# A change to a kernel

A Trainium2 kernel in raw Bass. Each change is traced through the code before it is run; then its result is given, and at the end why.

## The inputs

From the reference program:

~~~python
D_MODEL = 1024
BATCH = 1
SEQ = 256
DEPTH = 1
PLE_DIM = 256
N_DIFF_HEADS = 8
DIFF_HEAD_DIM = 64
DIFF_V_DIM = 2 * DIFF_HEAD_DIM
N_RET_HEADS = 4
RET_KEY_DIM = 128
RET_VAL_DIM = 2 * RET_KEY_DIM
D_FF = 4 * D_MODEL
Q_BLOCK = 128
RET_CHUNK = 128
EPS = 1e-6
DIFF_QK_W = N_DIFF_HEADS * 2 * DIFF_HEAD_DIM
DIFF_V_W = N_DIFF_HEADS * DIFF_V_DIM
RET_QK_W = N_RET_HEADS * RET_KEY_DIM
RET_V_W = N_RET_HEADS * RET_VAL_DIM
IN_SPLITS = (DIFF_QK_W, DIFF_QK_W, DIFF_V_W,
             RET_QK_W, RET_QK_W, RET_V_W, RET_V_W,
             D_MODEL, D_MODEL)
D_IN = sum(IN_SPLITS)
D_MIX = D_MODEL
MLA_HEADS = 8
MLA_NOPE = 64
MLA_ROPE = 32
MLA_V = 64
MLA_Q_RANK = 384
MLA_KV_RANK = 256
ROPE_BASE = 10000.0
MOBA_HEADS = 8
MOBA_HEAD_DIM = 64
MOBA_BLOCK = 256
MOBA_TOPK = 3
D_FF_2 = 2816
FFN_RES = 0.5
NEG_INF = -1e30
IN_SPLITS_2 = (MLA_Q_RANK, MLA_KV_RANK, MLA_ROPE,
             MOBA_HEADS * MOBA_HEAD_DIM, MOBA_HEADS * MOBA_HEAD_DIM, MOBA_HEADS * MOBA_HEAD_DIM)
def setup_inputs(seed=0):
    out = dict(first_inputs(seed))
    for name, value in second_inputs(seed + 1).items():
        if name != "x":
            out[name + "_2"] = value
    return out
def setup_inputs(seed=0):
    import zlib
    import numpy as np
    out = dict(_drawn_inputs(seed))
    spreads = {}
    factors = {'g_mix': 2.747,
     'lam_k1': 4.012,
     'lam_q2': 4.191,
     'g_diff_sub': 6.138,
     'g_ret_sub': 8.0,
     'g_mlp': 3.106,
     'g_ple': 200.0,
     'ffn1_norm_2': 6.52,
     'mix_norm_2': 6.453,
     'mla_q_norm_2': 8.0,
     'mla_kv_norm_2': 8.0,
     'ffn2_norm_2': 7.572,
     'final_norm_2': 20.45}
    for name, (base, spread) in spreads.items():
        noise = np.random.default_rng([zlib.crc32(name.encode()), seed]).standard_normal(out[name].shape)
        drawn = base * np.exp(spread * noise) if base else spread * noise
        out[name] = __import__('jax').numpy.asarray(drawn.astype(out[name].dtype))
    for name, factor in factors.items():
        out[name] = (out[name] * factor).astype(out[name].dtype)
    return out
~~~

## The kernel

This version passes the check below. Parts that the changes do not touch are left out, as marked.

~~~python
import math
from contextlib import ExitStack
import numpy as np
import concourse.bass as bass
from concourse import mybir
P = 128
D, TB, SEQ = 1024, 2, 256
KT = D // P
EPS = 1e-6
BIG = 1e30
RAW_SLOTS, HI_SLOTS = 6, 4
UNIT = 2048
HALF = 512
# ... lines 14 to 16 left out
DH, DHD = 8, 64
# ... lines 18 to 20 left out
IN_CB = 16
# ... lines 22 to 24 left out
MH, NOPE, ROPE, MV = 8, 64, 32, 64
QR, KVR = 384, 256
# ... lines 27 to 30 left out
U0, _n = {}, 0
for _name, _count in UNITS:
    U0[_name] = _n
# ... lines 34 to 38 left out
CB_IN2, CB_UQ, CB_UKV = IN_CB, IN_CB + len(IN2), IN_CB + len(IN2) + 2
# ... lines 40 to 46 left out
def unit_width(u):
# ... lines 48 to 51 left out
    if U0["uq"] <= u < U0["ukv"]:
        return 3 * QR
    return UNIT
def work_batches():
# ... lines 56 to 62 stand in the diff
            order += [("rv", k - 12)]
    order += [("ya", 0, 1)]
    order += [("ya", 1, h) for h in range(2)]
    order += [("yr", tb, h) for tb in range(TB) for h in range(2)]
    order += [("m", tb, h) for tb in range(TB) for h in range(2)]
    order += [("mlp", tb, h) for tb in range(TB) for h in range(2)]
    order += [("p",)]
# ... lines 70 to 76 stand in the diff
            order += [(kind + "v", j)]
    order += [("ffn2", tb, h) for tb in range(TB) for h in range(2)]
    return {name: n for n, name in enumerate(order)}
def score_maps():
    order = [("d", 0, 0), ("d", 0, 1)]
    for k in range(6, IN_CB):
        if k - 5 < DH:
            order += [("d", k - 5, 0), ("d", k - 5, 1)]
        if 11 <= k < 15:
            order += [("r", k - 11)]
    order += [("b", h) for h in range(BH)] + [("l", h) for h in range(MH)]
    return {name: n for n, name in enumerate(order)}
WB, SM = work_batches(), score_maps()
# ... lines 90 to 95 left out
SOFT = {("d", h, c): 2 * h + c for h in range(DH) for c in range(2)}
SOFT.update({("b", h): 2 * DH + h for h in range(BH)})
SOFT.update({("l", h): 2 * DH + BH + h for h in range(MH)})
SPLIT, LOW, _n, _m = {}, {}, 0, 0
for _name in WB:
    if _name[0] in COLUMN:
        SPLIT[_name], LOW[_name] = _n, _m
        _n, _m = _n + BLOCKS, _m + BLOCKS - 1
    elif _name[0] in ("p", "ya", "m", "ff", "f1", "f2", "cq", "ckv"):
        SPLIT[_name] = _n
# ... lines 106 to 112 stand in the diff
    return 2.0 ** (-8.0 * (h + 1) / 8)
def two_blocks(nc, x_d, p_d, g_mix, w_in, lam_q1, lam_k1, lam_q2, lam_k2, g_diff, g_ret, w_bd, w_br, w_out,
               g_mlp, w_ff1, w_ff2, g_ple, w_pg, w_pl, g_fin1, pos_d, g_ffn1, w_g1, w_u1, w_d1, g_mix2,
# ... lines 116 to 121 left out
    def sb(name, shape, dt=f32, where=None):
        size = (2 if dt == bf16 else 4) * int(np.prod(shape[1:]))
# ... lines 124 to 127 left out
        return nc.alloc_sbuf_tensor_at(name, shape, dt, offset=where)
# ... lines 129 to 176 left out
    L, aT0, aT1, bias0, bias1 = lay(named["hB_hi"], ("L", [P, 4, 384]), ("aT0", [P, 384]), ("aT1", [P, 384]),
                                    ("bias0", [P, 384]), ("bias1", [P, 384]))
    decay0, decay1 = lay(named["bias1"] + 4 * 384, ("decay0", [P, 384]), ("decay1", [P, 384]))
    aT, bias, decay, sT = [aT0, aT1], [bias0, bias1], [decay0, decay1], [sT0, sT1]
    fT0, fT1, act_r, act_f, pl_s, sg, pT0, pT1, p_sb, gain_mid, fE0, fE1 = lay(
# ... lines 182 to 188 left out
    (mq_tm, mk_tm, mv, mqT, mkT, cq, ckv, q_tm, k_tm, v_tm, qT, kT, pos_k, posdist, kr) = lay(
        arena, ("mq_tm", [P, TB, 512]), ("mk_tm", [P, TB, 512]), ("mv", [P, TB, 512]), ("mqT", [P, 4, SEQ]),
        ("mkT", [P, 4, SEQ]), ("cq", [P, TB, QR]), ("ckv", [P, TB, KVR + ROPE]),
        ("q_tm", [P, TB, MH, MQ]), ("k_tm", [P, TB, MH, MQ]), ("v_tm", [P, TB, MH, MV]),
        ("qT", [MQ, MH, SEQ]), ("kT", [MQ, MH, SEQ]), ("pos_k", [P, SEQ]), ("posdist", [P, 384]),
        ("kr", [P, TB, ROPE]))
# ... lines 195 to 204 left out
    bank = [ctx.enter_context(nc.psum_tensor(f"bank{i}", [P, HALF], f32)) for i in range(8)]
# ... lines 206 to 209 left out
    work = lambda name: bank[6 + WB[name] % 2]
# ... lines 211 to 213 left out
    def sem(name):
        sems[name] = ctx.enter_context(nc.semaphore(name))
        return sems[name]
# ... lines 217 to 222 left out
    lo_ready = sem("lo_ready")
# ... lines 224 to 236 left out
    work_done = sem("work_done")
    work_out = [sem("work_out0"), sem("work_out1")]
    split_hi = sem("split_hi")
    proj_done, proj_out = sem("proj_done"), sem("proj_out")
# ... lines 241 to 243 left out
    act_turned, turned_hi, turned_lo = sem("act_turned"), sem("turned_hi"), sem("turned_lo")
    up_done, act_ready, up_out = sem("up_done"), sem("act_ready"), sem("up_out")
# ... lines 246 to 252 stand in the diff
    yr_src = sem("yr_src")
    lam_prod, lam_exp = sem("lam_prod"), sem("lam_exp")
    pl_done, pl_out, pg_sig = sem("pl_done"), sem("pl_out"), sem("pg_sig")
    csq, c_src = sem("csq"), sem("c_src")
    pos_ready, ang_ready, trig_ready = sem("pos_ready"), sem("ang_ready"), sem("trig_ready")
    rot_ready, kr_ready = sem("rot_ready"), sem("kr_ready")
# ... lines 259 to 264 stand in the diff
    x_gain, mean_part, mean_ready, scaled = (sem(n) for n in ("x_gain", "mean_part", "mean_ready", "scaled"))
    out_done = sem("out_done")
    def unit_view(buf, n, cols):
        return buf[:, 0:n * cols].rearrange("p (t n) -> p t n", n=cols)
    block = ctx.enter_context(nc.Block())
    @block.sync
    def _(sp):
        def load(u, pieces, turns=0):
            if u >= RAW_SLOTS:
                sp.wait_ge(unit_used, u - RAW_SLOTS + 1 + 12 * turns)
            for dst, w in pieces:
                sp.dma_start(dst, w).then_inc(raw_in[u % RAW_SLOTS], 16)
        def narrow(u, w, kt0, n, c0, cols, turns=0):
# ... lines 278 to 306 left out
        for cb in range(IN_CB):
# ... lines 308 to 329 left out
        def gated(u, w_g, w_u, w_d):
# ... lines 331 to 333 left out
            def step(i, r=0, turns=0):
# ... lines 335 to 345 left out
        for n, (c0, cols) in enumerate(IN2):
# ... lines 347 to 380 left out
    def _(pe):
# ... lines 382 to 387 left out
        def products(outs, h, kt0, n, tb, u, cols, first, last, du=0, t0=0, operand=None):
            if u > 1:
                pe.wait_ge(lo_ready, u + 1 + du)
            for t in range(t0, n):
# ... lines 392 to 395 left out
                elif u < 2:
                    pe.wait_ge(lo_ready, u + 1)
# ... lines 398 to 402 left out
        def work_free(n, dw=0):
            if n >= 2:
                pe.wait_ge(work_out[n % 2], n // 2 + dw)
        def turn(name, blocks, dw=0):
            work_free(WB[name], dw)
            col = 0
            for blk in blocks:
                rows, cols = blk.shape[0], blk.shape[-1]
                mm = pe.transpose(work(name)[0:cols, col:col + rows], blk, ident)
                col += rows
            mm.then_inc(work_done, 1)
        def turned(name, dw=0):
            n = WB[name]
            pe.wait_ge(work_out[n % 2], n // 2 + 1 + dw)
# ... lines 417 to 421 left out
        def turn_rows(name, buf, tb, halves=range(2)):
            for h in halves:
# ... lines 424 to 429 left out
                turn((name, tb, h), [buf[:, tb, (4 * h + j) * P:(4 * h + j + 1) * P] for j in range(4)])
        def src_turn(name, tb):
            turn_rows(name, x if name in X_SUM else src, tb)
        def narrow_block(out, name, u, tb, cols, middle=None):
# ... lines 434 to 450 left out
        def apply_weights(name, a, v, cols):
            b = work(name)
            work_free(WB[name])
# ... lines 454 to 466 stand in the diff
                pe.wait_ge(qk_turned, len(BY_VEC))
            pe.wait_ge(score_out, SM["r", h] - 1)
# ... lines 469 to 472 left out
        def ret_out(h):
            pe.wait_ge(score_out, SM["r", h] + 1)
            pe.wait_ge(proj_out, copies(10))
            apply_weights(("rv", h), sT[h % 2], [vr[:, tb, h * RV:(h + 1) * RV] for tb in range(TB)], RV)
        def mix_turn(tb, half):
            pe.wait_ge(x_in[2 * tb + half], 16)
            turn(("mix", tb, half), [x[:, tb, (4 * half + j) * P:(4 * half + j + 1) * P] for j in range(4)])
        def gain_turn(n):
            pe.transpose(bank[4][:, 32 * n:32 * n + 32], g_rows[n][0:32, :], ident[0:32, 0:32]).then_inc(g_turned, 1)
        def first_products(t0, t1):
            out = proj(0, 0)[:, :]
            for t in range(t0, t1):
# ... lines 485 to 496 left out
                else:
                    pe.wait_ge(lo_ready, 1)
# ... lines 499 to 507 left out
        for cb in range(IN_CB):
            u = U0["in"] + 2 * cb
            if cb >= 2:
                pe.wait_ge(proj_out, copies(cb - 1))
            if cb == 0:
                sums = [[proj(0, tb)[:, :]] for tb in range(TB)]
                pe.wait_ge(x_in[0], 16)
                for n in range(BLOCKS):
                    mm = pe.transpose(first_bank(n), x[:, 0, n * P:(n + 1) * P], ident)
                    if n % 2:
                        mm.then_inc(work_done if n > 1 else first_turned, 1)
# ... lines 519 to 541 left out
                gain_turn(2)
            if cb == 5:
                pe.wait_ge(g_ready, 2)
# ... lines 545 to 551 stand in the diff
                    ret_scores(cb - 11)
                diff_out(cb - 6)
            if cb >= 12:
# ... lines 555 to 563 left out
        def square_product(name, h, u0, operand, before=None, steps=()):
            steps = dict(steps)
            for tb in range(TB):
                acc_free(name, tb)
                for j in range(4):
                    if j % 2 == 0 and operand not in COLUMN:
                        turned((operand, tb, j // 2))
# ... lines 571 to 582 left out
        pe.wait_ge(proj_out, copies(IN_CB))
# ... lines 584 to 589 left out
        def ff_up0(u0, norm):
            out = [up(0, 0)[:, :]]
            products(out, hA, 0, 4, 0, u0, HALF, True, False, operand=norm)
            turn_rows(norm, x, 1, (0,))
            products(out, hA, 4, 2, 0, u0 + 1, HALF, False, False, operand=norm)
# ... lines 595 to 604 stand in the diff
                    if j == 0 and i == 1:
                        acc_free(name, 1)
                    if j == 0 and i > 2:
                        pe.wait_ge(up_out, 2 * steps - 1 + tb + 2 * di)
# ... lines 609 to 615 left out
        turn(("p",), [p_sb[:, tb, k * P:(k + 1) * P] for k in range(2) for tb in range(TB)])
        def relu_up(i):
            u = U0["ff"] + (2 if i == 1 else 4 * (i - 1))
            for j in range(2):
                for tb in range(TB):
                    if j == 0 and i == 1:
                        acc_free("ff", 1)
                    if j == 0 and i > 2:
                        pe.wait_ge(up_out, 2 * (i - 1) + tb + 1)
# ... lines 625 to 628 left out
        def relu_down(i, tb, j):
            pe.wait_ge(f_ready, i + 1)
            if i == j == 0:
                acc_free("ff", tb)
                pe.wait_ge(up_out, 2 + 2 * tb)
# ... lines 634 to 644 left out
        pe.wait_ge(up_out, 2 * (last + 1))
# ... lines 646 to 652 left out
        for tb in range(TB):
# ... lines 654 to 664 left out
        def gated(name, norm, base):
            u, n = U0[name], FF2 // SUB
            ff_up0(u, norm)
            def down(v, i, tb, r=0, first=False, last=False):
                pe.wait_ge(turned_lo, TURNED[name] + i + 1 + 4 * r)
                return products([acc(tb, c)[:, :] for c in range(2)], fT, 2 * (i % 2), 2, tb, v, D, first, last,
                                12 * r)
            def step(i, r=0):
                v = u + 4 + 3 * (i - 2)
                ff_up(name, v, i, base + i, 12 * r, 4 * r)
                for tb in range(TB):
                    if i == 2:
                        acc_free(name, tb)
                        pe.wait_ge(up_out, 2 * base + 2 + 2 * tb)
# ... lines 679 to 692 left out
            else:
                pe.wait_ge(turned_lo, TURNED[name] + n)
                pe.wait_ge(lo_ready, v + 2)
# ... lines 696 to 705 left out
        def head_scores(kind, h):
            if kind == "b":
                half = slice(h % 2 * BD, h % 2 * BD + BD)
                scores(("b", h), mqT[half], mkT[half], h // 2)
            else:
                scores(("l", h), qT, kT, h)
        def pair(kind, j, beside, between=None):
            if between:
                between()
# ... lines 715 to 717 left out
            for h in (2 * j, 2 * j + 1):
                m = SOFT[kind, h]
                pe.wait_ge(a_ready, m - 2 * DH + 1)
                turn((kind + "a", h), [L[:, m % 4, b * P:(b + 1) * P] for b in range(3)])
            beside()
            name = (kind + "v", j)
            b = work(name)
            work_free(WB[name])
            for h in (2 * j, 2 * j + 1):
                turned((kind + "a", h))
                v = [mv[:, tb, h * BD:(h + 1) * BD] if kind == "b" else v_tm[:, tb, h, :] for tb in range(TB)]
                a, y = aT[h % 2], b[h % 2 * BD:(h % 2 + 1) * BD]
# ... lines 730 to 747 stand in the diff
                pe.wait_ge(proj_out, copies(cb - 1))
            if n == 0:
                pe.wait_ge(acc_out, 2 * ACC["f1"] + 1)
# ... lines 751 to 754 left out
            else:
                for j in range(2):
                    for tb in range(TB):
# ... lines 758 to 762 left out
                        if (n, j, tb) in between:
                            between[n, j, tb]()
        def queries(n):
            cb = CB_UQ + n
            pe.wait_ge(proj_out, copies(cb - 1))
            for tb in range(TB):
                turned(("cq", tb))
                mm = products([proj(cb, tb)[:, 0:QR]], cT, 0, 3, tb, U0["uq"] + n, QR, True, True)
                mm.then_inc(unit_used if tb else proj_done, 1)
        def keys_values(tb):
            pe.wait_ge(proj_out, copies(CB_UKV))
# ... lines 774 to 777 left out
        def turn_heads(buf, pairs=range(MH // 2)):
            for j in pairs:
                for n, (h, tb) in enumerate((h, tb) for h in (2 * j, 2 * j + 1) for tb in range(TB)):
                    mm = pe.transpose(bank[j][0:MQ, n * P:(n + 1) * P], buf[:, tb, h, :], ident)
                mm.then_inc(heads_done, 1)
        def turn_queries():
            pe.wait_ge(rot_ready, 2)
            pe.wait_ge(proj_out, copies(CB_UKV) + 2)
# ... lines 786 to 795 left out
        def output(n, tb, t0=0, t1=2):
            if n == 0:
                pe.wait_ge(proj_out, copies(CB_UKV) + 1 + tb)
            pe.wait_ge(cat_ready, n + 1)
            return products([acc(tb, c)[:, :] for c in range(2)], hA, 2 * O2_ROWS[n], t1, tb, U0["o2"] + n, D,
                            n == 0, n == 3 and t1 == 2, t0=t0)
        def output_step(n, tb):
# ... lines 803 to 810 stand in the diff
        queries(1)
        pe.wait_ge(proj_out, copies(CB_IN2 + 5))
# ... lines 813 to 833 left out
    def _(act):
# ... lines 835 to 844 left out
        def split(name, di=0):
            act.wait_ge(work_done, WB[name] + 1 + 2 * di)
            (dst, _), b = rows_of(name)
            if name[0] not in COLUMN:
                act.activation(dst, b, ACT.Copy).then_inc(split_hi, 1)
# ... lines 850 to 852 left out
            for n in range(BLOCKS):
                act.activation(dst[:, n, :], b[:, n, :], ACT.Copy, scale=g_col[:, c0 + n:c0 + n + 1]).then_inc(split_hi, 1)
# ... lines 855 to 878 left out
        def proj_copy(cb):
            dst = [(qk_tm[cb % 2], 0)] * 4 + [(va, 0), (va, HALF)] + [(qk_tm[cb % 2], 0)] * 2
# ... lines 881 to 883 left out
            buf, c0 = dst[cb]
            for tb in range(TB):
                proj_ready(cb, tb, U0["in"] + 2 * cb + 1)
                f = ACT.Sigmoid if cb > 12 else ACT.Copy
                act.activation(buf[:, tb, c0:c0 + HALF], proj(cb, tb)[:, :], f, scale=inv_rms("mix", tb))\
                   .then_inc(proj_out, 1)
# ... lines 890 to 895 left out
        def weights_copy(name, h):
            n = WB[name, h]
            act.wait_ge(work_done, n + 1)
            act.activation(aT[h % 2][:, :], work((name, h))[:, 0:384], ACT.Copy).then_inc(work_out[n % 2], 1)
        def diff_y(h):
            n = WB["v", h]
            act.wait_ge(work_done, n + 1)
# ... lines 903 to 905 left out
            y.then_inc(work_out[n % 2], 1)
        def ret_y(h):
            n = WB["rv", h]
            act.wait_ge(work_done, n + 1)
            act.activation(yr[:, :, h * RV:(h + 1) * RV], work(("rv", h))[:, :].rearrange("p (t n) -> p t n", n=RV),
                           ACT.Copy).then_inc(work_out[n % 2], 1)
# ... lines 912 to 921 left out
        def first_split(n):
# ... lines 923 to 925 left out
            else:
                act.wait_ge(work_done, 1)
# ... lines 928 to 940 left out
        hi(2)
        squares("mix", 0)
# ... lines 943 to 950 stand in the diff
                act.activation(ga[:, :, 0:HALF], ga[:, :, 0:HALF], ACT.Sigmoid).then_inc(gates_ready, 1)
            if k == IN_CB:
                split(("ya", 0, 0))
            if step >= 0:
                proj_copy(step)
            if k < IN_CB:
                hi(2 * k + 3)
            if 6 <= step < 14:
                diff_y(step - 6)
            if step >= 12:
                ret_y(step - 12)
            if k == IN_CB:
                split(("ya", 0, 1))
            if step == 5:
                act.wait_ge(lam_prod, 2)
                act.activation(lam_s[:, 2:4], lam_s[:, 0:2], ACT.Exp).then_inc(lam_exp, 1)
            if 5 <= step < 13:
                for c in range(2):
                    exps(SOFT["d", step - 5, c], SM["d", step - 5, c])
# ... lines 970 to 991 left out
        def step_ready(i, tb, last_unit, di=0, du=0):
            if tb == 0:
                act.wait_ge(up_done, i + 1 + di)
# ... lines 995 to 1009 left out
        for tb in range(TB):
# ... lines 1011 to 1062 left out
        def gated(name, norm, base):
            u, n = U0[name], FF2 // SUB
            def silu(i, tb, r=0):
                step_ready(base + i, tb, u + (1, 3)[i] if i < 2 else u + 3 * i - 1, 4 * r, 12 * r)
                act.activation(act_r[:, tb, 0:SUB], up(tb, i)[:, 0:SUB], ACT.Silu, scale=inv_rms(norm, tb))\
                   .then_inc(act_ready, 1)
            def turned_split(i, r=0):
                act.wait_ge(act_turned, TURNED[name] + i + 1 + 4 * r)
                act.activation(fT[0][:, 2 * (i % 2):2 * (i % 2) + 2, :], act_T[:, :, :], ACT.Copy).then_inc(turned_hi, 1)
# ... lines 1072 to 1075 left out
            turned_split(0)
            hi(u + 6)
            silu(1, 0)
            silu(1, 1)
            def step(i, r=0):
                v = u + 4 + 3 * (i - 2)
# ... lines 1082 to 1091 stand in the diff
                    step(i, r)
            hi(u + 33)
            act.wait_ge(unit_used, u + 31)
            turned_split(n - 1)
            hi(u + 34)
        gated("f1", "ffn1", DFF // HALF)
        def in2_copy(n):
            buf, cols = [(cq, QR), (ckv, KVR + ROPE), (mq_tm, 512), (mk_tm, 512), (mv, 512)][n]
            for tb in range(TB):
                proj_ready(CB_IN2 + n, tb, U0["in2"] + 2 * n + 1)
                act.activation(buf[:, tb, :], proj(CB_IN2 + n, tb)[:, 0:cols], ACT.Copy, scale=inv_rms("mix2", tb))\
                   .then_inc(proj_out, 1)
        def cat_split(n):
            b = WB[("l" if n < 2 else "b") + "v", 2 * (n % 2) + 1]
            for k in (b - 3, b):
                act.wait_ge(work_out[k % 2], k // 2 + 1)
            act.activation(hA[0][:, 2 * n:2 * n + 2, :], yT[:, 2 * n:2 * n + 2, :], ACT.Copy).then_inc(cat_hi, 1)
        def pair(kind, j, last):
            weights_copy(kind + "a", 2 * j)
            if not last:
                for h in (2 * j + 2, 2 * j + 3):
                    exps(SOFT[kind, h], SM[kind, h])
# ... lines 1114 to 1119 left out
        for n in range(1, 5):
# ... lines 1121 to 1126 left out
            if n == 2:
                act.wait_ge(proj_out, copies(CB_IN2 + 2))
# ... lines 1129 to 1142 left out
        def queries_copy():
            for tb in range(TB):
                proj_ready(CB_UQ, tb, U0["uq"])
                act.activation(q_tm[:, tb, 0:4, :], proj(CB_UQ, tb)[:, 0:QR].rearrange("p (h c) -> p h c", c=MQ), ACT.Copy,
                               scale=rsc[:, tb:tb + 1]).then_inc(proj_out, 1)
        def keys_values_copy(tb):
# ... lines 1149 to 1154 left out
            kv.then_inc(proj_out, 1)
# ... lines 1156 to 1170 left out
        for tb in range(TB):
# ... lines 1172 to 1215 left out
    def _(vec):
        chain = [0]
        def link(ins):
            chain[0] += 1
            ins.then_inc(vec_step, 1)
            vec.wait_ge(vec_step, chain[0])
        def lo(u, du=0):
            if u >= N_UNITS:
                return
            vec.wait_ge(hi_ready, u + 1 + du)
            w = unit_width(u)
            vec.tensor_tensor(w_lo[u % RAW_SLOTS][:, 0:w], raw[u % RAW_SLOTS][:, 0:w],
                              w_hi[u % HI_SLOTS][:, 0:w].bitcast(f32), ALU.subtract).then_inc(lo_ready, 1)
        def lo_half(u, n):
# ... lines 1230 to 1233 left out
            if n:
                t.then_inc(lo_ready, 1)
        def split(name, di=0):
# ... lines 1237 to 1240 left out
            vec.wait_ge(split_hi, SPLIT[name] + 1 + 2 * di)
            vec.tensor_tensor(dst, b, hi.bitcast(f32), ALU.subtract).then_inc(work_out[WB[name] % 2], 1)
        def low_blocks(name, blocks):
# ... lines 1244 to 1246 left out
            for n in blocks:
                vec.scalar_tensor_tensor(out=dst[:, n, :], in0=b[:, n, :], scalar=g_col[:, c0 + n:c0 + n + 1],
                                         in1=hi[:, n, :].bitcast(f32), op0=ALU.mult, op1=ALU.subtract)\
                   .then_inc(norm_lo if n < BLOCKS - 1 else work_out[WB[name] % 2], 1)
# ... lines 1251 to 1264 left out
        def logits(name, b, scale):
            m = SOFT[name]
            vec.wait_ge(score_done, SM[name] + 1)
            for tb, c in enumerate((slice(0, P), slice(P, 384))):
                t = vec.tensor_tensor_reduce(out=L[:, m % 4, c], in0=score(name)[:, c], in1=b[:, c], scale=-scale,
                                             scalar=3e38, op0=ALU.add, op1=ALU.min, accum_out=mn[:, m, tb:tb + 1])
            t.then_inc(score_out, 1)
        def qk_turn(cb, quarters):
            vec.wait_ge(proj_out, copies(cb + 1))
            dst, b0 = {0: (qaT, 0), 1: (qaT, 4), 2: (kaT, 0), 3: (kaT, 4), 6: (qrT, 0), 7: (krT, 0)}[cb]
            whole = qk_tm[cb % 2][:, :, :].rearrange("p t (b j f) -> p t b j f", j=4, f=32)
            there = dst[:, b0:b0 + 4, :].rearrange("p b (t a c) -> p t b a c", a=4, c=32)
            for a in quarters:
                for j in range(4):
                    t = vec.transpose(there[32 * j:32 * j + 32, :, :, a, :], whole[32 * a:32 * a + 32, :, :, j, :])
            if quarters[-1] == 3:
# ... lines 1281 to 1285 left out
        def combine(h):
            m = 2 * h
            vec.wait_ge(exp_ready, m + 2)
            link(vec.reciprocal(rsm[:, m:m + 2, :], sm[:, m:m + 2, :]))
            link(vec.scalar_tensor_tensor(out=qc[:, h, :], in0=rsm[:, m + 1, :], scalar=neglam[:, 0:1],
                                          in1=sm[:, m, :], op0=ALU.mult, op1=ALU.mult))
            for tb, c in enumerate((slice(0, P), slice(P, 384))):
# ... lines 1293 to 1299 stand in the diff
            for tb in range(TB):
                y = buf[:, tb, h * width:(h + 1) * width]
# ... lines 1302 to 1307 left out
        def first_piece(n):
# ... lines 1309 to 1313 left out
            vec.tensor_tensor(w_lo[u][:, cols], raw[u][:, cols], w_hi[u][:, cols].bitcast(f32), ALU.subtract)\
               .then_inc(lo_ready if n in (3, 5) else first_lo, 1)
# ... lines 1316 to 1320 left out
        def first_low(n):
            vec.wait_ge(split_hi, n + 2)
            for k in (n, n + 1):
                vec.scalar_tensor_tensor(out=hA[1][:, k, 0:P], in0=first_bank(k), scalar=g_col[:, k:k + 1],
                                         in1=hA[0][:, k, 0:P].bitcast(f32), op0=ALU.mult, op1=ALU.subtract)\
                   .then_inc(norm_lo if k < BLOCKS - 1 else work_out[0], 1)
# ... lines 1327 to 1339 left out
        for k in range(IN_CB):
            step = k - 1
# ... lines 1342 to 1351 left out
            if step < 4 and step in BY_VEC:
                qk_turn(step, range(2))
            if 5 <= step < 13:
                diff_logits(step - 5)
            if 11 <= step < 15:
                h = step - 11
# ... lines 1358 to 1361 left out
            if k - 1 in POOL_LOW:
                vec.wait_ge(lo_ready, 2 * k + 3)
            lo(2 * k + 3)
            if step < 4 and step in BY_VEC:
                qk_turn(step, range(2, 4))
            if 6 <= step < 14:
                head_squares("v", step - 6, src, P, DH, ssy, ysq, vjunk)
            if step >= 12:
                head_squares("rv", step - 12, yr, RV, RH, ssr, rsq, rjunk)
            if step == 5:
                vec.wait_ge(lam_exp, 1)
                link(vec.tensor_tensor(lam_s[:, 0:1], lam_s[:, 3:4], lam_s[:, 2:3], ALU.subtract))
# ... lines 1374 to 1379 stand in the diff
                vec.wait_ge(ystd, 1)
                vec.wait_ge(gd_in, 16)
                for n in range(2 * TB):
                    y = src[:, n // 2, n % 2 * HALF:(n % 2 + 1) * HALF].rearrange("p (h c) -> p h c", c=P)
                    r = rsy[:, n * DH // 2:(n + 1) * DH // 2]
                    link(vec.tensor_tensor(y, y, r.unsqueeze(2).to_broadcast([P, DH // 2, P]), ALU.mult))
# ... lines 1386 to 1389 left out
            if k not in POOL_LOW:
# ... lines 1391 to 1398 left out
        for tb in range(TB):
            y = yr[:, tb, :].rearrange("p (h c) -> p h c", c=RV)
            r = rsr[:, tb * RH:(tb + 1) * RH]
            link(vec.tensor_tensor(y, y, r.unsqueeze(2).to_broadcast([P, RH, RV]), ALU.mult))
# ... lines 1403 to 1409 left out
        vec.wait_ge(proj_out, copies(IN_CB))
# ... lines 1411 to 1442 left out
        def square(i, tb, r=0):
            vec.wait_ge(act_ready, 2 * i + tb + 1 + 6 * r)
            vec.scalar_tensor_tensor(out=act_f[:, tb, :], in0=up(tb, i)[:, :], scalar=0.0, in1=act_r[:, tb, :],
                                     op0=ALU.max, op1=ALU.mult).then_inc(up_out, 1)
# ... lines 1447 to 1450 left out
        def relu_turn(i):
            vec.wait_ge(up_out, 2 * i + 2)
            whole = act_f[:, :, :].rearrange("p t (k j f) -> p t k j f", j=4, f=32)
            there = relu_T[:, :, :].rearrange("p k (t a c) -> p t k a c", a=4, c=32)
# ... lines 1455 to 1458 left out
        def relu_low(i):
            vec.wait_ge(f_hi, i + 1)
            hi, dst = (t[:, :, :] for t in (fT, fE)[i % 2])
            vec.tensor_tensor(dst, relu_T[:, :, :], hi.bitcast(f32), ALU.subtract).then_inc(f_ready, 1)
        relu_turn(0)
        relu_low(0)
        vec.wait_ge(lo_ready, U0["ff"] + 6)
        lo(U0["ff"] + 6)
        for tb in range(TB):
            square(1, tb)
        relu_turn(1)
        for i in range(2, DFF // HALF):
# ... lines 1471 to 1478 left out
            if i == 2:
                vec.wait_ge(lo_ready, v + 5)
# ... lines 1481 to 1504 left out
        def mid_norm(tb):
# ... lines 1506 to 1508 left out
            vec.wait_ge(work_done, WB["ffn1", tb, 1] + 1)
# ... lines 1510 to 1521 left out
        def gated(name, norm_in, base, norm_out):
            u, n = U0[name], FF2 // SUB
            def multiply(i, tb, r=0):
                n = SQ[norm_in, tb]
                vec.wait_ge(act_ready, 2 * (base + i) + tb + 1 + 8 * r)
                vec.scalar_tensor_tensor(out=act_f[:, tb, 0:SUB], in0=up(tb, i)[:, SUB:2 * SUB], scalar=rs[:, n:n + 1],
                                         in1=act_r[:, tb, 0:SUB], op0=ALU.mult, op1=ALU.mult).then_inc(up_out, 1)
            def turn_act(i, r=0):
                vec.wait_ge(up_out, 2 * (base + i) + 2 + 8 * r)
                whole = act_f[:, :, 0:SUB].rearrange("p t (k j f) -> p t k j f", j=4, f=32)
                there = act_T[:, :, :].rearrange("p k (t a c) -> p t k a c", a=4, c=32)
                for a in range(4):
                    for j in range(4):
                        t = vec.transpose(there[32 * j:32 * j + 32, :, :, a, :], whole[32 * a:32 * a + 32, :, :, j, :])
                t.then_inc(act_turned, 1)
            def turned_low(i, r=0):
                vec.wait_ge(turned_hi, TURNED[name] + i + 1 + 4 * r)
                hi, dst = (t[:, 2 * (i % 2):2 * (i % 2) + 2, :] for t in fT)
                vec.tensor_tensor(dst, act_T[:, :, :], hi.bitcast(f32), ALU.subtract).then_inc(turned_lo, 1)
# ... lines 1541 to 1544 left out
            turned_low(0)
            vec.wait_ge(lo_ready, u + 6)
# ... lines 1547 to 1549 left out
            def step(i, r=0):
                v = u + 4 + 3 * (i - 2)
                turn_act(i - 1, r)
# ... lines 1553 to 1564 stand in the diff
                    step(i, r)
            turn_act(n - 1)
            turned_low(n - 1)
# ... lines 1568 to 1652 left out
        def normalize(kind, h):
# ... lines 1654 to 1656 left out
            for tb, c in enumerate((slice(0, P), slice(P, 384))):
                t = vec.tensor_scalar(L[:, m % 4, c], L[:, m % 4, c], rsm[:, m, tb:tb + 1], None, ALU.mult)
# ... lines 1659 to 1662 left out
        def pair_y(kind, j):
            n = WB[kind + "v", j]
            vec.wait_ge(work_done, n + 1)
            vec.tensor_copy(yT[:, j + (4 if kind == "b" else 0), :], work((kind + "v", j))[:, 0:SEQ])\
               .then_inc(work_out[n % 2], 1)
# ... lines 1668 to 1671 left out
        def pair(kind, j, last):
            if not last:
                next_pair(kind, j + 1)
            n = WB[kind + "a", 2 * j + 1]
            vec.wait_ge(work_done, n + 1)
            vec.tensor_copy(aT[1][:, :], work((kind + "a", 2 * j + 1))[:, 0:384]).then_inc(work_out[n % 2], 1)
        def heads_copy(first, buf, pairs=(0, 2)):
            for j in pairs:
# ... lines 1680 to 1691 stand in the diff
        trig_pairs()
        lo(U0["in2"] + 5)
        vec.wait_ge(csq, 4)
        vec.wait_ge(gain_in, GAIN["c"])
        for tb in range(TB):
            for n, (buf, c0, cols) in enumerate(((cq, 0, QR), (ckv, QR, KVR))):
                vec.tensor_tensor(buf[:, tb, 0:cols], buf[:, tb, 0:cols], gain[:, c0:c0 + cols], ALU.mult)\
                   .then_inc(c_src, 1)
        lo(U0["in2"] + 6)
# ... lines 1701 to 1716 stand in the diff
        normalize_pair("b", 0)
        vec.wait_ge(cstd, 1)
        vec.wait_ge(proj_out, copies(CB_UQ + 1))
        for tb in range(TB):
            if tb == 0:
                vec.wait_ge(proj_done, CB_UQ + 2)
            else:
                vec.wait_ge(unit_used, U0["uq"] + 2)
            vec.tensor_scalar(q_tm[:, tb, 4:8, :], proj(CB_UQ + 1, tb)[:, 0:QR].rearrange("p (h c) -> p h c", c=MQ),
                              rsc[:, tb:tb + 1], None, ALU.mult).then_inc(proj_out, 1)
# ... lines 1727 to 1775 left out
    def _(pool):
        chain = [0]
        def link(ins):
            chain[0] += 1
            ins.then_inc(pool_step, 1)
            pool.wait_ge(pool_step, chain[0])
# ... lines 1782 to 1795 left out
        def low(u):
            pool.wait_ge(hi_ready, u + 1)
            pool.wait_ge(lo_ready, u)
            w = unit_width(u)
            pool.tensor_tensor(w_lo[u % RAW_SLOTS][:, 0:w], raw[u % RAW_SLOTS][:, 0:w],
                               w_hi[u % HI_SLOTS][:, 0:w].bitcast(f32), ALU.subtract).then_inc(lo_ready, 1)
        def head_bias(k, base, slope, scale):
            pool.tensor_scalar(bias[k % 2][:, :], base, slope / scale, 1.0, ALU.mult, ALU.mult).then_inc(bias_ready, 1)
        pool.memset(nhalf[:, :], -0.5).then_inc(nhalf_ready, 1)
        pool.wait_ge(nhalf_ready, 1)
        def gain_rows(n, *rows):
            for k, g in enumerate(rows):
# ... lines 1808 to 1819 left out
        for k in POOL_LOW[:4]:
            low(2 * k + 4)
        pool.wait_ge(mask_in, 16)
        for h in range(DH):
# ... lines 1824 to 1831 stand in the diff
        pool.wait_ge(ysq, TB * DH)
        inverse_rms(ssy[:, :], msy[:, :], rsy[:, :], P).then_inc(ystd, 1)
# ... lines 1834 to 1841 left out
        for n in (5, 7, 8):
            low(U0["ff"] + n)
# ... lines 1844 to 1846 left out
        for tb in range(TB):
# ... lines 1848 to 1851 left out
        for tb in range(TB):
# ... lines 1853 to 1857 left out
            link(inverse_rms(ss[:, n:n + 1], ms[:, n:n + 1], rs[:, n:n + 1], D))
            pool.tensor_tensor(rs[:, n:n + 1], rs[:, n:n + 1], rs[:, m:m + 1], ALU.mult).then_inc(rstd_ready, 1)
        for n in (5, 7):
            low(U0["f1"] + n)
# ... lines 1862 to 1864 left out
        def block_bias(h):
            if h >= 2:
                pool.wait_ge(score_out, SM["b", h - 2] + 1)
# ... lines 1868 to 1877 stand in the diff
        pool.wait_ge(kr_ready, 1)
        for n in range(2):
            four = slice(n * MH // 2, (n + 1) * MH // 2)
            q_rot = q_tm[:, :, four, NOPE:MQ]
            pool.wait_ge(proj_out, copies(CB_UQ + n + 1))
            rotate(pool, link, q_rot, q_rot, rot_t[:, :, four, :], heads(cos2), heads(sin2)).then_inc(rot_ready, 1)
# ... lines 1884 to 1888 left out
        for n in (5, 7):
            low(U0["f2"] + n)
# ... lines 1891 to 1934 left out
~~~

## The check

Each version is built for the chip and then run in the instruction-level simulator with its race detector on. The run must end, and the outputs must be finite and agree with the reference within bounds. A version can fail by a data race, a semaphore race, a deadlock, NaN or inf, wrong values, a read of memory that it has not written, or a refusal by the build. The simulator fills memory that was never written with NaN and refuses most reads of bytes that still belong to an earlier tile.

## Change 1, to the kernel above

~~~diff
--- before.py
+++ after.py
@@ -56,7 +56,7 @@
     order = [("mix", 0, 0), ("mix", 1, 0), ("mix", 0, 1), ("mix", 1, 1)]
     for k in range(IN_CB):
         if 6 <= k < 14:
-            order += [("a", k - 6), ("v", k - 6)]
+            order += [("v", k - 6)]
         if k == IN_CB - 1:
             order += [("ya", 0, 0)]
         if 12 <= k:
@@ -70,7 +70,7 @@
     order += [("ple", tb, h) for tb in range(TB) for h in range(2)]
     order += [("ffn1", tb, h) for tb in range(TB) for h in range(2)]
     order += [("mix2", tb, h) for tb in range(TB) for h in range(2)]
-    order += [("mq", tb) for tb in range(TB)] + [("cq", 0), ("cq", 1), ("ckv",)] + [("mk", tb) for tb in range(TB)]
+    order += [("cq", 0), ("cq", 1), ("ckv",)]
     for kind in "bl":
         for j in range(BH // 2):
             order += [(kind + "a", 2 * j), (kind + "a", 2 * j + 1)]
@@ -106,7 +106,7 @@
         _n += 1
 TURNED = {"f1": 0, "f2": FF2 // SUB}
 BY_VEC = (0, 1, 2, 3, 6, 7)
-POOL_LOW = (1, 2, 3, 4, 6, 7)
+POOL_LOW = (1, 2, 3, 4, 6, 7, 8, 9, 10, 11, 12, 13)
 def copies(cb):
     return 2 * cb
 def alibi(h):
@@ -246,7 +246,6 @@
     score_done, score_out = sem("score_done"), sem("score_out")
     bias_ready = sem("bias_ready")
     exp_ready = sem("exp_ready")
-    comb_ready = sem("comb_ready")
     ysq, rsq = sem("ysq"), sem("rsq")
     ystd, rstd_r, cstd = sem("ystd"), sem("rstd_r"), sem("cstd")
     gates_ready = sem("gates_ready")
@@ -259,6 +258,8 @@
     heads_done = sem("heads_done")
     heads_out = [sem("heads_out0"), sem("heads_out1")]
     k_full = sem("k_full")
+    a_turned = sem("a_turned")
+    m_turned = sem("m_turned")
     a_ready, cat_hi, cat_ready = sem("a_ready"), sem("cat_hi"), sem("cat_ready")
     vec_step, pool_step = sem("vec_step"), sem("pool_step")
     last_half, half_added, half_squared = sem("last_half"), sem("half_added"), sem("half_squared")
@@ -454,13 +455,9 @@
             pe.matmul(b[:, 0:cols], a[:, 0:P], v[0], start=True, stop=True)
             pe.matmul(b[:, cols:2 * cols], a[:, P:2 * P], v[0], start=True, stop=False)
             pe.matmul(b[:, cols:2 * cols], a[:, 2 * P:384], v[1], start=False, stop=True).then_inc(work_done, 1)
-        def diff_turn(h):
-            pe.wait_ge(comb_ready, h + 1)
-            w = L[:, SOFT["d", h, 1] % 4, :]
-            turn(("a", h), [w[:, j * P:(j + 1) * P] for j in range(3)])
         def diff_out(h):
             pe.wait_ge(proj_out, copies(6))
-            turned(("a", h))
+            pe.wait_ge(a_turned, h + 1)
             apply_weights(("v", h), aT[h % 2], [va[:, tb, h * P:(h + 1) * P] for tb in range(TB)], P)
         def ret_scores(h):
             if h == 0:
@@ -545,7 +542,6 @@
                 pe.wait_ge(qk_turned, 4)
                 diff_scores(0)
             if 6 <= cb < 14:
-                diff_turn(cb - 6)
                 if cb < 13:
                     diff_scores(cb - 5)
                 else:
@@ -595,10 +591,6 @@
             turn_rows(norm, x, 1, (1,))
             products(out, hA, 4, 4, 0, u0 + 1, HALF, False, True, t0=2, operand=norm).then_inc(up_done, 1)
             narrow_block(up(1, 0)[:, :], norm, u0, 1, HALF)
-        def ff_turn(name, i, done, cols, di=0, blocks=range(TB)):
-            for tb in blocks:
-                pe.wait_ge(up_out, done - 1 + tb + 2 * di)
-                turn((name, i, tb), [act_f[:, tb, j * P:(j + 1) * P] for j in range(cols // P)], di)
         def ff_up(name, u, i, steps, du=0, di=0):
             for j in range(2):
                 for tb in range(TB):
@@ -730,18 +722,13 @@
                 pe.matmul(y[:, 0:SEQ], v[0], a[:, 0:SEQ], start=True, stop=False, skip_group_check=True)
                 mm = pe.matmul(y[:, P:SEQ], v[1], a[:, SEQ:384], start=False, stop=True, skip_group_check=True)
             mm.then_inc(work_done, 1)
-        def heads_turn(name, buf, n):
-            pe.wait_ge(proj_out, copies(CB_IN2 + n + 1))
-            for tb in range(TB):
-                turn((name, tb), [buf[:, tb, b * P:(b + 1) * P] for b in range(4)])
         def cq_turn():
             pe.wait_ge(c_src, 4)
             for tb in range(TB):
                 turn(("cq", tb), [cq[:, tb, k * P:(k + 1) * P] for k in range(3)])
         def ckv_turn():
             turn(("ckv",), [ckv[:, tb, k * P:(k + 1) * P] for k in range(2) for tb in range(TB)])
-        between = {(3, 1, 1): lambda: heads_turn("mq", mq_tm, 2), (4, 0, 0): cq_turn, (4, 0, 1): ckv_turn,
-                   (4, 1, 0): lambda: heads_turn("mk", mk_tm, 3)}
+        between = {(4, 0, 0): cq_turn, (4, 0, 1): ckv_turn}
         for n, (_, cols) in enumerate(IN2):
             cb, u = CB_IN2 + n, U0["in2"] + 2 * n
             if n >= 2:
@@ -803,8 +790,7 @@
             mm = output(n, tb)
             if tb:
                 mm.then_inc(unit_used, 1)
-        for tb in range(TB):
-            turned(("mk", tb))
+        pe.wait_ge(m_turned, 2)
         for h in range(2):
             head_scores("b", h)
         queries(0)
@@ -943,8 +929,6 @@
         squares("mix", 1)
         for k in range(IN_CB + 1):
             step = k - 1
-            if 6 <= step < 14:
-                weights_copy("a", step - 6)
             if k == 14:
                 act.wait_ge(proj_out, copies(13))
                 act.activation(gr[:, :, :], gr[:, :, :], ACT.Silu).then_inc(gates_ready, 1)
@@ -1082,10 +1066,15 @@
                 if i > 2:
                     hi(v + 2, r)
                 hi(v + 3, r)
-                turned_split(i - 1, r)
+                if i > 2:
+                    turned_split(i - 1, r)
                 hi(v + 4, r)
+                if i == 2:
+                    act.wait_ge(up_out, 2 * base + 4)
                 for tb in range(TB):
                     silu(i, tb, r)
+                if i == 2:
+                    turned_split(1)
             step(2)
             with act.Fori(0, 2) as r:
                 for i in range(3, 7):
@@ -1293,7 +1282,16 @@
                 t = vec.scalar_tensor_tensor(out=L[:, (m + 1) % 4, c], in0=L[:, (m + 1) % 4, c],
                                              scalar=qc[:, h, tb:tb + 1], in1=L[:, m % 4, c],
                                              op0=ALU.mult, op1=ALU.add)
-            t.then_inc(comb_ready, 1)
+            link(t)
+        def weights_turn(h):
+            if h >= 2:
+                vec.wait_ge(work_done, WB["v", h - 2] + 1)
+            whole = L[:, (2 * h + 1) % 4, :].rearrange("p (b j f) -> p b j f", j=4, f=32)
+            there = aT[h % 2][:, :].rearrange("p (b a c) -> p b a c", a=4, c=32)
+            for a in range(4):
+                for j in range(4):
+                    t = vec.transpose(there[32 * j:32 * j + 32, :, a, :], whole[32 * a:32 * a + 32, :, j, :])
+            t.then_inc(a_turned, 1)
         def head_squares(name, h, buf, width, heads, sums, counter, scratch):
             n = WB[name, h]
             vec.wait_ge(work_out[n % 2], n // 2 + 1)
@@ -1374,6 +1372,7 @@
                 link(vec.tensor_scalar(neglam[:, :], lam_s[:, 0:1], -LAM_INIT, None, ALU.add))
             if 5 <= step < 13:
                 combine(step - 5)
+                weights_turn(step - 5)
             if 7 <= k < 11:
                 qk_turn(6 + (k - 7) // 2, range(k % 2 * -2 + 2, k % 2 * -2 + 4))
             if k == 15:
@@ -1553,12 +1552,17 @@
                 if i > 2:
                     lo(v + 2, 12 * r)
                     lo(v + 3, 12 * r)
-                turned_low(i - 1, r)
-                if i == 2:
-                    vec.wait_ge(lo_ready, v + 4)
-                lo(v + 4, 12 * r)
+                if i > 2:
+                    turned_low(i - 1, r)
+                    lo(v + 4, 12 * r)
+                else:
+                    vec.wait_ge(act_turned, TURNED[name] + 2)
                 for tb in range(TB):
                     multiply(i, tb, r)
+                if i == 2:
+                    turned_low(1)
+                    vec.wait_ge(lo_ready, v + 4)
+                    lo(v + 4)
             step(2)
             with vec.Fori(0, 2) as r:
                 for i in range(3, 7):
@@ -1680,12 +1684,15 @@
                 vec.wait_ge(heads_done, first + j + 1)
                 vec.tensor_copy(buf[:, 2 * j:2 * j + 2, :], bank[j][0:MQ, :].rearrange("p (h t) -> p h t", t=SEQ))\
                    .then_inc(heads_out[0], 1)
-        def turned_copy(name, dst):
-            n = WB[name]
-            vec.wait_ge(work_done, n + 1)
-            rows = dst.shape[0]
-            vec.tensor_copy(dst, work(name)[0:rows, :].rearrange("p (b t) -> p b t", t=dst.shape[-1]))\
-               .then_inc(work_out[n % 2], 1)
+        def heads_turn(n, buf, dst, quarters=range(4)):
+            vec.wait_ge(proj_out, copies(CB_IN2 + n + 1))
+            whole = buf[:, :, :].rearrange("p t (b j f) -> p t b j f", j=4, f=32)
+            there = dst[:, :, :].rearrange("p b (t a c) -> p t b a c", a=4, c=32)
+            for a in quarters:
+                for j in range(4):
+                    t = vec.transpose(there[32 * j:32 * j + 32, :, :, a, :], whole[32 * a:32 * a + 32, :, :, j, :])
+            if quarters[-1] == 3:
+                t.then_inc(m_turned, 1)
         lo(U0["in2"] + 3)
         positions()
         lo(U0["in2"] + 4)
@@ -1701,16 +1708,14 @@
         rotate(vec, link, ckv[:, :, KVR:KVR + ROPE], kr[:, :, :], rope_t[:, :, :], cos2[:, :, :], sin2[:, :, :])\
             .then_inc(kr_ready, 1)
         lo(U0["in2"] + 7)
-        lo(U0["in2"] + 8)
-        for tb in range(TB):
-            turned_copy(("mq", tb), mqT[:, :, tb * P:(tb + 1) * P])
-        lo(U0["in2"] + 9)
+        heads_turn(2, mq_tm, mqT)
+        heads_turn(3, mk_tm, mkT, range(2))
         split(("cq", 0))
         split(("cq", 1))
+        heads_turn(3, mk_tm, mkT, range(2, 4))
         split(("ckv",))
+        vec.wait_ge(lo_ready, U0["uq"])
         lo(U0["uq"])
-        for tb in range(TB):
-            turned_copy(("mk", tb), mkT[:, :, tb * P:(tb + 1) * P])
         lo(U0["uq"] + 1)
         next_pair("b", 0)
         lo(U0["ukv"])
@@ -1824,8 +1829,9 @@
             if h >= 2:
                 pool.wait_ge(score_out, SM["d", h - 2, 1] + 1)
             head_bias(h, negdist, alibi(h), DHD ** -0.5)
-            if h in (1, 2):
+            if h > 0:
                 low(2 * (5 + h) + 4)
+        low(2 * 13 + 4)
         for h in (2, 3):
             pool.wait_ge(score_out, SM["r", h - 2] + 1)
             pool.dma_start(decay[h % 2][:, :], decay_d[h]).then_inc(decay_in[h % 2], 16)
@@ -1868,10 +1874,12 @@
             head_bias(DH + h, posdist[:, :], alibi(h), BD ** -0.5)
         for h in range(2):
             block_bias(h)
+        low(U0["in2"] + 8)
         pool.wait_ge(csq, 4)
         for n, cols in enumerate((QR, KVR)):
             r = inverse_rms(ssc[:, 2 * n:2 * n + 2], msc[:, 2 * n:2 * n + 2], rsc[:, 2 * n:2 * n + 2], cols)
         r.then_inc(cstd, 1)
+        low(U0["in2"] + 9)
         for h in range(2, 4):
             block_bias(h)
         heads = lambda t: t[:, :, :].unsqueeze(2).to_broadcast([P, TB, MH // 2, ROPE])
~~~

### Trace

1. Hunks in order.
- `work_batches`: drops `("a", h)`, `("mq", tb)`, `("mk", tb)`. This renumbers `WB`, the bank `6 + WB % 2`, and the `work_out` parities.
- `POOL_LOW` grows to include k = 8..13.
- `comb_ready` is gone; `a_turned` and `m_turned` are new.
- PE: `diff_turn` removed; `diff_out` waits on `a_turned`; the unused `ff_turn`, and `heads_turn` with its `between` entries, removed; `turned(("mk", tb))` becomes `m_turned` 2.
- ACT: `weights_copy("a", ..)` removed. In gated step 2, `turned_split(1)` moves behind `silu(2)`, with a wait on `up_out`.
- Vector: `weights_turn` added; gated step 2 reordered; `turned_copy` replaced by `heads_turn`; `lo(in2+8)` and `lo(in2+9)` removed.
- Pool: `low` for h = 1..7, then `low(30)`, then `low(in2+8)` and `low(in2+9)`.

2. Batch numbers. The mix batches are 0..3. v0..v5 become 4..9, then v6=10, rv0=11, v7=12, rv1=13, rv2=14, ya00=15, rv3=16, ya01=17. PE issues `diff_out(cb-6)` and then, from cb = 12, rv, which is the same order. Each v batch has one increment, in `diff_y`, on `work_out[n % 2]`. v0 (n=4) needs `work_out[0] >= 2` from mix batches 0 and 2; v1 (n=5) needs `work_out[1] >= 2` from 1 and 3. The total shift after v7 is 8, and 12 after the mk batches, so later parities are unchanged. `cat_split` uses `b - 3`, and a pair still has three batches. Splits count through `SPLIT`, which never listed a, mq or mk. The counts agree.

3. Does `weights_turn` give the right transpose? The view of L is `p (b j f)` with b=3, and of aT `p (b a c)`. The write is aT[32j+f, 128b+32a+c] = L[32a+c, 128b+32j+f]. Each 32×32 block is transposed by the Vector engine and the code places the block, so three full 128×128 transposes result. This fits the Trainium skill's vector page, where the engine transposes only 32×32 blocks. Both operands are fp32 in SBUF with shape [32, 3, 32]. Each instruction has a single input, so the two-input quadrant hazard does not arise.

4. Is L complete when it is read? The same skill page says program order does not make a Vector read-after-write safe. `link(t)` increments `vec_step` and waits for it; t is the second `tb` instruction, and the first completes earlier on the in-order engine. The read is ordered.

5. aT reuse. h=0 and h=1 are the first two buffers. h=2 waits `work_done >= WB["v",0]+1 = 5`, so PE has finished with aT[0]. h=7 waits for v5, batch 9, so 10. PE reads after `a_turned >= h+1`, and the increment sits on the last of 16 in-order transposes. The slot of L is 2h+1 mod 4; for h up to 5 its next writer is `logits` for h+2 on the same engine, two trips later. ACT's `exps` should follow `score_out`, though its body is left out. The aT address is shared with earlier owners in omitted layout lines; L beside it is first written in the same trip.

6. Can the head pipeline lock? PE at cb=6 issues `diff_scores(1)` and then waits `a_turned` 1. Vector k=6 runs logits(0), lo(15), combine(0) and the turn, none needing PE's v0. At k=8 the turn waits for v0, issued at cb=6. At k=13 it waits for v5, issued at cb=11. ACT needs no aT. The removed ACT waits guarded only the copy out of the work bank, and that bank batch no longer exists. No cycle appears.

7. Low units. Pool h=1..7 gives units 16, 18, .. 28, then 30, matching k=6..13. Vector at k waits `lo_ready >= 2k+3` when k-1 is in `POOL_LOW`: k=9 waits 21, after pool unit 20; k=14 waits 31, after unit 30. Vector skips units 2k+4 for exactly those k. Each number has one owner and the increments are chained.

8. Does a `low` before a bias starve Vector? At k=12, logits for h=6 need bias 6. Pool issued that after `low(24)`, which needs lo(23), done at k=10. `low(30)` precedes the decay DMA for h=2. It needs lo(29), done in Vector k=13, and the hi of unit 30 on ACT. Decay 2 is needed by Vector at k=14. ACT's k=13 work needs v6, rv0 and the scores of h=7, all earlier than decay 2. That closes without a cycle.

9. Gated step 2, ACT. `silu(2, tb)` overwrites act_r, still read by `multiply(1)`. The guard is `act.wait_ge(up_out, 2 * base + 4)`: base counts two each, plus multiply 0 and 1, makes 2·base+4. The same formula serves f2.

10. Gated step 2, Vector. `turn_act(1)` reads act_f, the new wait on `act_turned` TURNED+2 drains it, then `multiply(2)` writes act_f. Then `turned_low(1)` waits `turned_hi` TURNED+2, which ACT gives after silu(2). silu(2) needs `up_done` from units u+4 and u+5, whose low parts precede the step. PE's `down(1)` belongs to the next step and waits `turned_lo` TURNED+2. act_T stays intact until `turn_act(2)`, after `turned_low(1)` has waited for the hi read. `lo(v+4)` is delayed, but only step 3's up needs it, and `multiply(2)` does not. `wait lo_ready v+4` is met by pool unit u+7, which needs lo(u+6). No cycle.

11. The mq and mk turns. The view [32, 2, 4, 32] writes mqT[32j+f, b, 128t+32a+c] = mq_tm[32a+c, t, 128b+32j+f], the same form as `qk_turn`. Data comes after `proj_out` copies(CB_IN2+3) and +4. `m_turned` increments once for mq and once with quarters 2..3 of mk, total 2, matching PE. The first mk half is older on the same in-order queue.

12. in2 units 8 and 9. Pool `low(in2+8)` waits for lo(in2+7), which in Vector follows `csq`, `c_src` and the rotation, and none of those printed lines waits for `cstd`. `low(in2+9)` follows `cstd`; csq comes from ACT squares needing only the copies of n=0 and 1. Vector waits `lo_ready >= U0["uq"]`, ten units past in2, before its own.

13. Could `heads_turn(3)` before `split(("cq", 0))` lock? It needs ACT's copy of n=3, from PE's units in2+6 and in2+7, whose low parts are done. PE's cq turn need not be answered first. A cycle would need ACT to place its ckv split before the n=3 copy; those ACT lines are left out, so this stays a small residual risk.

14. Weighing. No printed line shows an unordered pair, a wrong count or a cycle. The riskiest new access is `weights_turn` writing aT while PE reads it, closed by `vec.wait_ge(work_done, WB["v", h - 2] + 1)`. The act_r overwrite is closed by `up_out` 2·base+4. The forecast is a pass, with the omitted ACT order around the cq splits as the main doubt.

Verdict before the run: it passes the check (chance of passing: 83 in 100).

### Result

The version failed with a data race.

~~~text
RaceCondition: Single-core race (core 0)
WRITE(act_T_136) without proper synchronization with prior op READ(act_T_136) which is DVE instruction #783, but this WRITE is only synchronized with DVE instructions through #782.
Prior Instruction I-7989 : DVE TensorTensor wait:S[turned_hi]>=2 out=[dt.float32r@fT_lo_125_set+512:[[1024, 128], [1, 512]]] in=[dt.float32@act_T_136_set:[[512, 128], [1, 512]], dt.float32@fT_hi_124_set+512:[[1024, 128], [1, 512]]] op=AluOpType.subtract  update:S[turned_lo]++1
Current Instruction I-8003 : DVE StreamTranspose wait:S[up_out]>=R[DVE_tmp_8000] out=[dt.float32@act_T_136_set:[[512, 32], [128, 2], [256, 2], [1, 32]]] in=[dt.float32@act_f_127_set:[[1024, 32], [512, 2], [128, 2], [1, 32]]] 
~~~

## Trying a fix

The read, DVE #783, is the subtract of `turned_low(1)` in f1: it waits for `turned_hi` 2 and increments `turned_lo`. The write is a transpose of `turn_act(2)`, which opens step 3 with a wait on `up_out`. The last increment which that wait counts comes from `multiply(2, 1)`, hence #782. Before the change `turned_low(1)` stood ahead of the multiplies, so the same wait covered it. The change moved it behind them, and queue order alone does not order the write of `act_T` after the read. Step 10 checked only ACT's read. A repair can wait on the subtract's own increment, `turned_lo` at `TURNED[name] + 2`, before step 3. Placing it after `lo(v + 4)` keeps the new order. Later steps keep `turned_low` before the multiplies; f2 shares the function.

~~~diff
--- before.py
+++ after.py
@@ -1564,4 +1564,5 @@
                     vec.wait_ge(lo_ready, v + 4)
                     lo(v + 4)
+                    vec.wait_ge(turned_lo, TURNED[name] + 2)
             step(2)
             with vec.Fori(0, 2) as r:
~~~

The new wait makes the Vector engine see its second subtract complete before `turn_act(2)` writes `act_T`. The count is 2 in f1 and 13 in f2, since f1 adds eleven. Its increment comes from an earlier instruction of the same queue, so no cycle arises, and the next increment follows the wait. The remaining risk is a second fault in f2, the `heads_turn` transposes or the new Pool units, which the run had not yet reached. Chance of passing: 85 in 100.

The patched version passed the check.

The run confirms that the wait on `turned_lo` closes the race and that no second fault shows under this check; the patched version was not run on a chip. It cures the fault by ordering the transposes of step 3 behind the subtract of `turned_low(1)`; the wait could also stand in `turn_act`. The forecast's "the new Pool units, which the run had not yet reached" is true only of in2+8 and in2+9: Vector had already waited for `lo_ready` 31, past unit 30.

## Why change 1 failed

The deciding rule comes from the message: a compute instruction's write must be synchronised with an earlier compute instruction's read of the same bytes, even on one engine.

For a chip, the Trainium skill's VectorE page measures stale read-after-write on one engine and says that one intervening op removes it. This pair is write-after-read, with `lo(v + 4)` between. Harm looks unlikely but is not settled.

The trace in hindsight. Step 10 went wrong. It says "act_T stays intact until `turn_act(2)`, after `turned_low(1)` has waited for the hi read". That wait shows that ACT has finished reading `act_T`. It says nothing about when Vector's own read finishes, although step 4 had asked for a wait on the same engine.

The printed code was enough: `turn_act` has one wait, `2 * (base + i) + 2 + 8 * r`, and the hunk puts `turned_low(1)` behind the increments that it counts.

Step 14's "No printed line shows an unordered pair" falls with it, and its riskiest accesses were the wrong ones. The main doubt, ACT order around the cq splits, did not surface as a failure, and the patched version adds only a Vector wait. Step 9, on `act_r`, stands: its `up_out` count is right.

To carry over. When a change moves a Vector instruction past the one whose semaphore increment a later wait counts, recheck every buffer that the moved instruction reads or writes: that wait no longer covers the instruction, so a later write of bytes that it reads, or a later read or write of bytes that it writes, needs some other wait or an explicit drain, even if both share the Vector engine.
